# A change to a kernel

A Trainium2 kernel in raw Bass. Each change is traced through the code before it is run; then its result is given, and at the end why.

## The inputs

From the reference program:

~~~python
D_MODEL = 1024
BATCH = 1
SEQ = 256
DEPTH = 2
HEAD_DIM = 64
A_HEADS = 4
IDX_HEADS = 8
IDX_DIM = 64
DSA_TOPK_MAX = 256
DSA_IDX_SCALE = (IDX_HEADS ** -0.5) * (IDX_DIM ** -0.5)
B_HEADS = 4
MOBA_BLOCK = 256
MOBA_TOPK = 3
MOBA_Q_CHUNK = 64
C_HEADS = 8
Q_BLOCK = 128
D_FF = 2816
ROPE_THETA = 10000.0
RMS_EPS = 1e-6
A_WIDTH = A_HEADS * HEAD_DIM
B_WIDTH = B_HEADS * HEAD_DIM
C_WIDTH = C_HEADS * HEAD_DIM
MIX_WIDTH = A_WIDTH + B_WIDTH + C_WIDTH
IN_SIZES = (A_WIDTH, HEAD_DIM, HEAD_DIM, IDX_HEADS * IDX_DIM, IDX_DIM, IDX_HEADS,
            B_WIDTH, B_WIDTH, B_WIDTH,
            C_WIDTH, C_WIDTH, C_WIDTH, C_HEADS, C_WIDTH)
IN_WIDTH = sum(IN_SIZES)
CTX_LEN = 256
GRID_W = 64
N_EVEN = (DEPTH + 1) // 2
N_ODD = DEPTH // 2
EPS = 1e-6
ML_HEADS = 4
ML_DQK = 128
ML_DV = 128
ML_CHUNK = 64
ML_QK_W = ML_HEADS * ML_DQK
ML_W = ML_HEADS * ML_DV
ML_GATES = 4 * ML_HEADS
GLA_HEADS = 4
GLA_DK = 64
GLA_DV = 128
GLA_LR = 16
GLA_TAU = 16.0
GLA_CHUNK = 32
RW_HEAD = 64
def setup_inputs(seed=0):
    out = dict(first_inputs(seed))
    for name, value in second_inputs(seed + 1).items():
        if name != "x":
            out[name + "_2"] = value
    return out
def setup_inputs(seed=0):
    import zlib
    import numpy as np
    out = dict(_drawn_inputs(seed))
    spreads = {}
    factors = {'a_q_norm': 5.354,
     'a_k_norm': 4.771,
     'b_q_norm': 5.813,
     'b_k_norm': 6.247,
     'c_q_norm': 5.351,
     'c_k_norm': 4.983,
     'norm_g_2': 3.111,
     'ffn_conv_b_2': 8.0,
     'ev_conv_b_2': 200.0,
     'ev_gla_b_2': 5.902,
     'ev_head_g_2': 113.06,
     'rw_w1_2': 176.774,
     'rw_w2_2': 172.854,
     'rw_a0_2': 5.859,
     'rw_a1_2': 5.848,
     'rw_a2_2': 5.867,
     'rw_w0_2': 3.816}
    for name, (base, spread) in spreads.items():
        noise = np.random.default_rng([zlib.crc32(name.encode()), seed]).standard_normal(out[name].shape)
        drawn = base * np.exp(spread * noise) if base else spread * noise
        out[name] = jnp.asarray(drawn.astype(out[name].dtype))
    for name, factor in factors.items():
        out[name] = (out[name] * factor).astype(out[name].dtype)
    return out
~~~

## The kernel

This version passes the check below. Parts that the changes do not touch are left out, as marked.

~~~python
from contextlib import ExitStack
from collections import namedtuple
import numpy as np
import concourse.bass as bass
from concourse import mybir
F32 = mybir.dt.float32
F32R = mybir.dt.float32r
ALU = mybir.AluOpType
ACT = mybir.ActivationFunctionType
AX = mybir.AxisListType
E05 = float(np.exp(np.float64(-0.5)))
WS = 2048
# ... lines 13 to 15 left out
WHIGH = RING + NSLOT * WS
# ... lines 17 to 42 left out
        self.eng, self.step, self.steps, self.before = eng, step, 0, None
# ... lines 44 to 54 left out
class Vector(Line):
    def tt(self, o, a, b, op, then=None):
        self.turn()
        self.done(self.eng.tensor_tensor(o, a, b, op), then)
    def tsc(self, o, a, s1, s2, op0, op1, then=None):
        self.turn()
        if op1 is None:
            self.done(self.eng.tensor_scalar(o, a, s1, None, op0), then)
        else:
            self.done(self.eng.tensor_scalar(o, a, s1, s2, op0, op1), then)
    def stt(self, o, a, s, b, op0, op1, then=None):
        self.turn()
        self.done(self.eng.scalar_tensor_tensor(out=o, in0=a, scalar=s, in1=b, op0=op0, op1=op1), then)
    def copy(self, o, i, then=None):
        self.turn()
        self.done(self.eng.tensor_copy(o, i), then)
    def red(self, o, i, op, then=None):
        self.turn()
        self.done(self.eng.tensor_reduce(o, i, AX.X, op), then)
    def peak(self, o, i, then=None):
        self.turn()
        self.done(self.eng.tensor_reduce(o, i, AX.X, ALU.max, negate=True), then)
    def recip(self, o, i, then=None):
        self.turn()
        self.done(self.eng.reciprocal(o, i), then)
# ... lines 80 to 92 left out
    def act(self, o, i, f, then=None, bias=0.0, scale=1.0, total=None):
        self.turn()
        if total is None:
            self.done(self.eng.activation(o, i, f, bias=bias, scale=scale), then)
        else:
            self.done(self.eng.activation(o, i, f, bias=bias, scale=scale, accum_out=total), then)
    def copy(self, o, i, then=None, scale=1.0):
        self.turn()
        self.done(self.eng.activation(o, i, ACT.Copy, scale=scale), then)
class Pool(Line):
    def tt(self, o, a, b, op, then=None):
        self.turn()
        self.done(self.eng.tensor_tensor(o, a, b, op), then)
class Tensor:
    def __init__(self, eng):
        self.eng, self.taken = eng, [()] * 8
    def bank(self, b, *taken_by):
        for tick in self.taken[b]:
            self.eng.wait_ge(*tick)
        self.taken[b] = taken_by
    def mm(self, o, l, r, a, z, then=None):
        ins = self.eng.matmul(o, l, r, start=a, stop=z)
        if then is not None:
            ins.then_inc(*then.of.next(then.key))
    def tr(self, o, i, ident, then=None):
# ... lines 118 to 120 left out
def bc(ap, n):
    return ap.unsqueeze(2).to_broadcast([ap.shape[0], ap.shape[1], n])
# ... lines 123 to 198 left out
def program(nc, dr, out):
    ctx = ExitStack()
    with ctx:
# ... lines 202 to 205 left out
        def signal(name, keys):
            return Signal(sem(name), keys)
# ... lines 208 to 211 left out
        def bank(i):
            return psum[:, i, :]
# ... lines 214 to 218 left out
        small = sb("small", [128, 256])
# ... lines 220 to 222 left out
        SLAB = 43264
# ... lines 224 to 235 left out
        wide = at("wide", [128, SLAB - WHIGH], WHIGH)
# ... lines 237 to 244 left out
        ident = C("ident")
# ... lines 246 to 261 left out
        w_free = signal("w_free", [key for key, _, _ in plan])
# ... lines 263 to 265 left out
        for key, _, _ in plan:
# ... lines 267 to 274 left out
        def landed(key):
            return slot_in[slot_of[key]], slot_load[key]
        def raw(key):
            return ring[:, slot_of[key], 0:width[key]]
# ... lines 279 to 288 left out
        def split_act(A, key):
# ... lines 290 to 292 left out
            se.wait_ge(*landed(key))
# ... lines 294 to 306 left out
        def mms(T, specs, then=None):
            for n, (o, l, r, a, z) in enumerate(specs):
                T.mm(o, l, r, a, z, then if n == len(specs) - 1 else None)
        def trs(T, specs, then=None):
            for n, (o, i) in enumerate(specs):
                T.tr(o, i, ident, then if n == len(specs) - 1 else None)
# ... lines 313 to 346 left out
        XMAT = [wide[:, 4096 * (1 + i):4096 * (2 + i)] for i in range(2)]
        XT = wide[:, 25856:29952].rearrange("p (k t) -> p k t", k=8)
        x_whole = wide[:, 8192:10240].rearrange("p (k t) -> p k t", k=8)
        ntmp = sb("ntmp", [128, 256])
# ... lines 351 to 473 left out
        def ffn_pe(T, i):
# ... lines 475 to 480 left out
            for f in range(22):
                key = ("gu", i, f)
                te.wait_ge(*(w_lo[key] if is_split(key) else landed(key)))
# ... lines 484 to 717 left out
        TWO = range(2)
# ... lines 719 to 741 left out
        HEADS = ([("a", i, 4 + i // 2, i % 2, 19, V0) for i in range(4)]
# ... lines 743 to 782 left out
        def mod_pe(T, l, n, g):
            place, spad, _ = spare_of(l, n)
# ... lines 785 to 789 left out
            T.eng.wait_ge(*landed(key))
# ... lines 791 to 794 left out
        def mod_turn_pe(T, l, n):
            _, _, mrow = spare_of(l, n)
# ... lines 797 to 812 left out
        def mod_vectors(D, l, n):
            place, spad, _ = spare_of(l, n)
# ... lines 815 to 930 left out
        def scores_pe(T, l, it):
# ... lines 932 to 940 left out
            for a, hd in enumerate(heads):
                _, _, qi, half, ki, _ = HEADS[hd]
# ... lines 943 to 1246 left out
        def gate_of(q):
# ... lines 1248 to 1252 left out
            elif q[0] == "e":
                y, scr = YO[:, 0:2] if q[-1] else YO[:, 2:4], arena[:, 10256:10768]
            else:
                y, scr = RYO, wide[:, 20480:20992]
# ... lines 1257 to 1263 left out
        def gate_squares(A, q, n):
            dst, y, col, w, scr, sm, b = gate_of(q)
            if n:
                A.act(small[:, 216:217], ident[:, 0:1], ACT.Sqrt)
# ... lines 1268 to 1271 left out
        def gate_root(A, q):
            sm = gate_of(q)[5]
            A.eng.wait_ge(*gm_ok[q])
            A.act(sm[:, 8:10], sm[:, 8:10], ACT.Sqrt, gr_ok(q))
        def gate_pe(T, q):
            dst, y, col, w, scr, sm, b = gate_of(q)
            T.eng.wait_ge(*md_ok[1 if q[0] == "r" or q[1] == 5 else 0, 1 if q[0] == "c" else 0])
            for n in TWO:
                T.bank(b + n, gd_ok[q, n])
                for k in range(4):
                    T.mm(bank(b + n)[:, 128 * k:128 * k + 128], mD[:, col, 4 * n + k, w:w + 1].to_broadcast([128, 128]),
                         ident, True, True, gb_mm((q, n)) if k == 3 else None)
# ... lines 1284 to 1290 left out
        def gates_dve(D, qs):
            for q in qs:
                sm = gate_of(q)[5]
                D.eng.wait_ge(*gs_ok[q, 1])
                D.stt(sm[:, 4:6], sm[:, 0:2], 1e-6, sm[:, 2:4], ALU.add, ALU.add)
                D.recip(sm[:, 8:10], sm[:, 4:6], gm_ok(q))
                gate_mult(D, q, 1)
            for q in qs:
                dst, y, col, w, scr, sm, b = gate_of(q)
                D.eng.wait_ge(*gr_ok[q])
                for n in TWO:
                    for j in TWO:
                        d = dst[:, j, 512 * n:512 * n + 512]
                        D.stt(d, y[:, j, 512 * n:512 * n + 512], sm[:, 8 + j:9 + j], d, ALU.mult, ALU.add,
                              ga_ok((q, n)) if j else None)
        FOUR = range(4)
# ... lines 1307 to 1315 left out
        LA = wide[:, 2048 * SLOTS[0]:2048 * SLOTS[0] + 2048].rearrange("p (b n) -> p b n", b=4)
        MPF = [wide[:, 2048 * i:2048 * i + 2048] for i in SLOTS[1:]]
        LS1, LS2 = [x.rearrange("p (b n) -> p b n", b=4) for x in MPF]
        MPT = [x.rearrange("p (k t) -> p k t", k=4) for x in MPF]
        RM = [wide[:, 6144 + 512 * i:6656 + 512 * i] for i in TWO]
        GEXA, GEXB, GDX, GQTA, GQTB, GKTA, GKTB, GKZ, GATA, GATB, GQB, GKBT, CMT = [
            wide[:, 7168 + 512 * i:7680 + 512 * i] for i in range(13)]
        GEX, GQT, GKT, GAT = (GEXA, GEXB), (GQTA, GQTB), (GKTA, GKTB), (GATA, GATB)
        GSS = wide[:, 13824:14208]
# ... lines 1325 to 1334 left out
        SUMS = small[:, 0:32].rearrange("p (b h) -> p b h", h=8)
        ORD = ({0: 0, 1: 1, 2: 2, 3: 3}, {1: 0, 0: 1, 3: 2, 2: 3})
        DIAG = (C("U"), C("L"))
        bl = small[:, 64:68]
# ... lines 1339 to 1345 left out
        et_a = signal("et_a", [(n, tb) for n in FOUR for tb in FOUR])
        et_d = signal("et_d", FOUR)
        la_mm, la_ok = [signal(n, FOUR) for n in ("la_mm", "la_ok")]
# ... lines 1349 to 1392 left out
        def before_of(z, tb):
            return [kb for kb in FOUR if ORD[z][kb] <= ORD[z][tb]]
# ... lines 1395 to 1406 left out
        def ev_pe(T):
# ... lines 1408 to 1428 left out
            for n in range(5):
                w = 512 if n < 4 else 16
                for g in TWO:
# ... lines 1432 to 1434 left out
                    for tb in FOUR:
# ... lines 1436 to 1438 left out
                        c = slice(128 * tb, 128 * tb + 128)
                        for k in FOUR:
# ... lines 1441 to 1451 left out
            for tb in FOUR:
# ... lines 1453 to 1458 left out
            for k in range(8):
                T.bank(k, yl_ok[k])
                te.wait_ge(*yn_ok[k])
                trs(T, [(bank(k)[:, 128 * tb:128 * tb + 128], Y8[:, tb, 128 * k:128 * k + 128]) for tb in FOUR], yt_mm(k))
            for k in range(8):
                te.wait_ge(*yl_ok[k])
            for n in TWO:
                for g in TWO:
# ... lines 1467 to 1469 left out
                    for tb in FOUR:
# ... lines 1471 to 1473 left out
                        c = slice(128 * tb, 128 * tb + 128)
                        for k in FOUR:
# ... lines 1476 to 1484 left out
        def mlstm_pe(T):
            te = T.eng
            for t in range(4):
                for z in [x for x in TWO if t == x]:
# ... lines 1489 to 1492 left out
                    for tb in FOUR:
# ... lines 1494 to 1499 left out
                    for tb in FOUR:
                        T.mm(bank(6)[0:4, 128 * tb:128 * tb + 128], MG[:, tb, 8 * z:8 * z + 4], ident, True, True,
# ... lines 1502 to 1511 left out
            for j, ph in STEPS:
                if j < 8 and ph == 0:
                    hd, z, _ = stage_of(j)
# ... lines 1515 to 1517 left out
                    T.mm(bank(5), ident[0:4, hd:hd + 1].to_broadcast([4, 128]), RM[z][0:4, :], True, True, ml_mm(("bm", j)))
# ... lines 1519 to 1527 left out
                if 0 < j < 9 and ph == 3:
                    p = j - 1
                    hd, z, _ = stage_of(p)
# ... lines 1531 to 1541 left out
        def gates_turned(T, z, what):
# ... lines 1543 to 1552 left out
            trs(T, [(bank(b)[:, 4 * tb:4 * tb + 4], src[0:4, 128 * tb:128 * tb + 128]) for tb in FOUR], row_mm((z, what)))
        def mlstm_act(A):
# ... lines 1555 to 1561 left out
            for j, ph in STEPS:
# ... lines 1563 to 1579 left out
                if j % 2 and j < 9 and ph == 3:
                    p = j - 1
                    se.wait_ge(*ml_d["r", p])
                    for tb in FOUR:
# ... lines 1584 to 1596 left out
        def mlstm_dve(D):
            ve = D.eng
            for t in range(4):
                for z in [x for x in TWO if t == x + 1]:
# ... lines 1601 to 1603 left out
                    D.tsc(RM[z][0:4, :], RM[z][0:4, :], -1.0, None, ALU.mult, None, row_d((z, "neg")))
                for z in [x for x in TWO if t == x]:
# ... lines 1606 to 1608 left out
                    D.tt(RG[z][0:4, :], bank(6)[0:4, :], RB[z][0:4, :], ALU.subtract, row_d((z, "g")))
# ... lines 1610 to 1617 left out
            for j, ph in STEPS:
                if j < 8 and ph == 0:
# ... lines 1620 to 1622 left out
                    D.stt(ED.rearrange("p (b t) -> p b t", b=4), bm(STRICT[j % 2], 4), -1e30,
                          bank(5).rearrange("p (b t) -> p b t", b=4), ALU.mult, ALU.add, ml_d(("e", j)))
                if 0 < j < 9 and ph < 3:
# ... lines 1626 to 1628 left out
                    for n in ((0,), (1,), (2, 3))[ph]:
# ... lines 1630 to 1632 left out
                        D.stt(e, bank(6 + n % 2)[:, lo:hi], 128 ** -0.5, e, ALU.mult, ALU.mult, ml_d(("p", p, n)))
                if 0 < j < 9 and ph == 3:
                    p = j - 1
                    hd, z, _ = stage_of(p)
# ... lines 1637 to 1642 left out
                    D.stt(dn[:, 4:8], dn[:, 0:4], -1.0, dn[:, 0:4], ALU.mult, ALU.max)
                    D.tt(dn[:, 4:8], dn[:, 4:8], em[:, 16 * z + hd:16 * z + 16:4], ALU.max)
                    D.recip(dn[:, 8:12], dn[:, 4:8], None if z else ml_d(("r", p)))
                    for tb in FOUR if z else ():
                        y = Y8[:, tb, 128 * hd:128 * hd + 128]
                        D.stt(y, bank(6 + tb // 2)[:, 256 * (tb % 2):256 * (tb % 2) + 128], dn[:, 8 + tb:9 + tb], y,
                              ALU.mult, ALU.add, ml_d(("y", p)) if tb == 3 else None)
                if j > 1 and j % 2 and ph == 1:
                    hd = j // 2 - 1
                    ve.wait_ge(*ml_a["sq", hd])
                    D.red(SUMS[:, :, hd], q8[:, hd, :].rearrange("p (b d) -> p b d", b=4), ALU.add, ml_d(("rd", hd)))
# ... lines 1654 to 1662 left out
        def gla_pe(T):
            te = T.eng
            for t in TICKS:
                if t < 28:
# ... lines 1667 to 1670 left out
                    for c in FOUR:
                        T.mm(bank(0)[:, 128 * c:128 * c + 128], LA[:, c, 256 * z + 128 * hp:256 * z + 128 * hp + 128], w,
                             True, True, gl_mm(("dx", t)) if c == 3 else None)
                for u in unit_at(t, 10):
                    z, v0 = u // 2, 256 * (u % 2)
                    te.wait_ge(*gl_d["st", u])
                    for a in TWO:
                        te.wait_ge(*gl_a["hi", u, a])
                        T.bank(3 + a, gl_d["y", u, a] if z else gl_a["y", u])
                        for n, c in enumerate(chunk_order(z)):
                            s = slice(128 * c, 128 * c + 128)
                            T.mm(bank(3 + a)[:, s], GAT[a][:, s], GV[:, c, v0 + 128 * a:v0 + 128 * a + 128], n == 0, False)
                    for n, c in list(enumerate(chunk_order(z)))[1:]:
                        s = slice(128 * c, 128 * c + 128)
                        for a in TWO:
                            r = slice(64 * a, 64 * a + 64)
                            T.mm(bank(3 + a)[:, s], GQB[r, s], GSS[r, 128 * n - 128:128 * n], False, False,
                                 gl_mm(("os", u)) if n == 3 and a else None)
                for u in unit_at(t, 11):
                    v0 = 256 * (u % 2)
                    te.wait_ge(*gl_d["cm", u])
                    for a in TWO:
                        for c in FOUR:
                            for g in FOUR:
                                r = slice(32 * g, 32 * g + 32)
# ... lines 1696 to 1711 left out
        def scores(T, i):
# ... lines 1713 to 1716 left out
            rows = [slice(64 * a, 64 * a + 64) for a in TWO]
            if kind == "ek":
                te.wait_ge(*gl_d["kt", i])
                T.bank(2, gl_a["kbt", u])
                trs(T, [(bank(2)[:, 128 * c:128 * c + 128], k[:, 128 * c:128 * c + 128]) for c in FOUR], gl_mm(("kbt", u)))
            elif kind == 4:
                for a in TWO:
                    T.bank(3 + a, gl_a["hi", u, a])
                    T.mm(bank(3 + a), ident[0:4, 8:9].to_broadcast([4, 128]), cst[0:4, 0:512], True, False)
# ... lines 1726 to 1728 left out
            if kind > 2:
                m = 16 << (kind - 2)
                for c in FOUR:
# ... lines 1732 to 1736 left out
            elif kind == 2:
                for c in FOUR:
                    for g in FOUR:
# ... lines 1740 to 1744 left out
            else:
# ... lines 1746 to 1748 left out
                for c in FOUR:
                    for g in FOUR:
# ... lines 1751 to 1800 left out
        def decayed(D, i):
# ... lines 1802 to 1813 left out
            elif kind == "eb":
# ... lines 1815 to 1818 left out
            elif kind == 0:
# ... lines 1820 to 1822 left out
            elif kind == 1:
# ... lines 1824 to 1833 left out
        def gla_dve(D):
            ve = D.eng
            D.fill(GKZ, 0.0)
            for t in TICKS:
                for u in unit_at(t, 5):
                    ve.wait_ge(*gl_mm["dx", t])
                    D.tsc(GDX, bank(0), 1360.0, -1360.0, ALU.min, ALU.max, gl_d(("cl", t)))
# ... lines 1841 to 1847 left out
                for u in unit_at(t, 6):
# ... lines 1849 to 1852 left out
                    for n in (1, 2):
                        c = chunk_order(u // 2)[n]
                        D.stt(GSS[:, 128 * n:128 * n + 128], GSS[:, 128 * n - 128:128 * n], bl[:, c:c + 1],
# ... lines 1856 to 1874 left out
                for u in unit_at(t, 13):
                    if u > 1:
                        ve.wait_ge(*gl_a["sq", u])
                        D.red(SUMS[:, :, 2 * u:2 * u + 2], squares_of(u), ALU.add, gl_d(("rd", u)))
# ... lines 1879 to 1883 left out
        def log_parts(i):
# ... lines 1885 to 1887 left out
            return (MG[:, :, 8 * z + 4:8 * z + 8],
                    small[:, 128 + 32 * z:144 + 32 * z].rearrange("p (b n) -> p b n", b=4),
                    small[:, 144 + 32 * z:160 + 32 * z].rearrange("p (b n) -> p b n", b=4))
        def ev_act(A):
            se = A.eng
            norm_act(A, ("e", 0))
            for c in range(13):
# ... lines 1895 to 1899 left out
                elif c < 12:
# ... lines 1901 to 1911 left out
            for n in range(5):
                split_on(split_act, A, ("evt", n, 0))
                for tb in FOUR if n < 4 else ():
# ... lines 1915 to 1919 left out
                    elif n == 1:
                        A.act(MOG[:, tb, 0:512], p, ACT.Sigmoid, then)
                    elif n == 2:
# ... lines 1923 to 1934 left out
            A.act(small[:, 216:217], ident[:, 0:1], ACT.Sqrt)
            split_act(A, ("evo", 1, 0))
            se.wait_ge(*ym_ok[0])
            A.act(small[:, 96:128], small[:, 96:128], ACT.Sqrt, yq_ok(0))
# ... lines 1939 to 1955 left out
        def ev_dve(D):
# ... lines 1957 to 1959 left out
            for c in range(13):
                if c < 8:
# ... lines 1962 to 1964 left out
                    D.stt(y[:, :, 1:256], x[:, :, 0:255], cw[:, 0, c:c + 1], y[:, :, 1:256], ALU.mult, ALU.add)
                    D.stt(y[:, :, 0:255], x[:, :, 1:256], cw[:, 2, c:c + 1], y[:, :, 0:255], ALU.mult, ALU.add, ef_d(c))
# ... lines 1967 to 1978 left out
            for tb in FOUR:
# ... lines 1980 to 1982 left out
            for tb in FOUR:
# ... lines 1984 to 1987 left out
            for i in range(3):
                x, a, b = log_parts(i)
                D.stt(a, x, -1.0, x, ALU.mult, ALU.min, lsn_d(i))
            for i in range(3):
                x, a, b = log_parts(i)
                ve.wait_ge(*lsn_a[i])
                D.stt(x, x, 0.0, a, ALU.min, ALU.subtract, lsn_ok(i))
            both(gla_dve(D), mlstm_dve(D))
            D.tsc(small[:, 32:64], small[:, 0:32], 1.0 / 128, 1e-6, ALU.mult, ALU.add)
            D.recip(small[:, 96:128], small[:, 32:64], ym_ok(0))
            root = small[:, 96:128].rearrange("p (b h) -> p b h", h=8)
            ve.wait_ge(*yq_ok[0])
            for k in range(10):
                if k < 8:
                    y = Y8[:, :, 128 * k:128 * k + 128]
                    D.tt(y, y, bc(root[:, :, k], 128), ALU.mult, yn_ok(k))
                if k > 1:
                    ve.wait_ge(*yh_ok[k - 2])
                    D.stt(xl(512)[:, k - 2, :], bank(k - 2), P("hg2")[:, k - 2:k - 1], xh(512)[:, k - 2, :].bitcast(F32),
                          ALU.mult, ALU.subtract, yl_ok(k - 2))
# ... lines 2008 to 2019 left out
        XX = wide[:, 0:4096].rearrange("p (k t) -> p k t", k=8)
        XM = [x.rearrange("p (k t) -> p k t", k=8) for x in XMAT]
        XMH = [XMAT[0][:, 2048 * i:2048 * i + 2048].rearrange("p (k t) -> p k t", k=8) for i in range(2)]
        K, KK, AK = [wide[:, 12288 + 4096 * i:16384 + 4096 * i].rearrange("p (k t) -> p k t", k=8) for i in range(3)]
        TH, GS, TA = wide[:, 24576:25088], wide[:, 25088:25344], wide[:, 25344:25856]
        R = hc[:, :, :].rearrange("p b (k t) -> p (b k) t", t=256)
        BV = XMAT[0][:, 0:2048].rearrange("p (k t) -> p k t", k=8)
        YZ = XMAT[0][:, 2048:4096].rearrange("p (c k v) -> p c k v", c=4, k=8)
        VZ = XMAT[1].rearrange("p (c k v) -> p c k v", c=8, k=8)
        VT = wide[:, 25856:29952].rearrange("p (k t) -> p k t", k=8)
        SQUARES = [wide[:, 29952 + 512 * i:30464 + 512 * i] for i in range(6)]
        ROOTS = wide[0:16, 25344:25856]
        LW = wide[:, 0:4096].rearrange("p (b n) -> p b n", b=4)
        RYO = wide[:, 12288:14336].rearrange("p (b n) -> p b n", b=2)
        mu = P("mu").rearrange("p (i k) -> p i k", i=6)
        kv = P("kv").rearrange("p (i k) -> p i k", i=3)
        okv = small[:, 64:72]
        PC = small[:, 96:112]
# ... lines 2038 to 2042 left out
        eye = C("eye")
        hs = C("hs")
        PAIR = eye.unsqueeze(1).unsqueeze(1).to_broadcast([128, 2, 4, 64])
        lx = P("lnx").rearrange("p (i k) -> p i k", i=2)
        LEAD = 6
        spare = [[x, 0] for x in [wide[:, 25344:33024]] + [ring[:, i, :] for i in range(3)]]
# ... lines 2049 to 2058 left out
        STFT, SIT, SUT, SATB, SRAB, SKA, SRH = [[blocks(2) for _ in TWO] for _ in range(7)]
        SE13 = [unit(2).rearrange("p (k t) -> p k t", k=4) for _ in TWO]
        SAL, SBE, SE2, SLT, SMJ, STD, SMT, SWW, SUS = [[blocks() for _ in TWO] for _ in range(9)]
# ... lines 2062 to 2065 left out
        ITEMS = [(tb, g) for tb in FOUR for g in TWO]
# ... lines 2067 to 2080 left out
        LWS = [(z, tb, n) for z in TWO for tb in FOUR for n in TWO]
        lw_mm = signal("lw_mm", [x for x in LWS if x[1:] != (3, 1)])
        lw_ok = signal("lw_ok", LWS)
        def chunk(n):
            return n if n < 8 else (3, 2, 1, 0, 7, 6, 5, 4)[n - 8]
        def late(n):
            return chunk(n) >= 4
# ... lines 2088 to 2105 left out
                    + [(n, "rab")] * (new and late(n)) + [(n, "q4")] * new)
        ROUNDS = range(17)
        def scan_keys(names):
            return [key for n in ROUNDS for key in names(n)]
        sc_mm = [signal(f"sc_mm{g}", scan_keys(mm_names)) for g in TWO]
# ... lines 2111 to 2119 stand in the diff
                  "fab": "fab", "m4": "m4"}
        order_of = scan_keys(mm_names)
        bank_no = [{key: 4 * g + n % 4 for n, key in enumerate(order_of)} for g in TWO]
        def scan_bank(g, key):
            return bank(bank_no[g][key])
# ... lines 2125 to 2128 left out
        def decay_item_pe(T, z, tb, n, b):
            te = T.eng
            key = ("rw2", z)
            te.wait_ge(*landed(key))
            w = raw(key)
            s = slice(64 * z, 64 * z + 64)
# ... lines 2135 to 2147 left out
        def scan_pe(T, g):
# ... lines 2149 to 2153 left out
            mm, a_, d_, p_ = sc_mm[g], sc_a[g], sc_d[g], sc_p[g]
            def take(key):
                T.bank(bank_no[g][key], a_[key[0], BY_ACT[key[1]]] if key[1] in BY_ACT else d_[key])
            def quarters(o, terms, then=None):
                for a in FOUR:
                    for k, (l, r) in enumerate(terms):
                        for i in TWO:
                            p = slice(64 * i, 64 * i + 64)
# ... lines 2162 to 2170 left out
            for n in ROUNDS:
                new, old, m = n < 16, n > 0, n - 1
                ka, rh = SKA[g][:, n % 2], SRH[g][:, n % 2]
                values = VZ[:, chunk(m), 4 * g:4 * g + 4, :] if old else None
# ... lines 2175 to 2177 left out
                if new:
                    z, c = n // 8, chunk(n)
                    te.wait_ge(*lw_ok[z, 3, 1])
                    take((n, "cum"))
                    r = slice(64 * (c % 2), 64 * (c % 2) + 64)
                    o = scan_bank(g, (n, "cum")).rearrange("p (k t) -> p k t", k=4)
                    for a in FOUR:
# ... lines 2185 to 2188 left out
                if old:
# ... lines 2190 to 2196 left out
                if old:
                    te.wait_ge(*a_[m, "w"])
# ... lines 2199 to 2204 left out
                if old:
                    te.wait_ge(*a_[m, "us"])
                    if late(m):
                        te.wait_ge(*d_[m, "rab"])
                        one((m, "y"), (SRAB[g][:, 1], values), (SRH[g][:, m % 2], state), (SRAB[g][:, 0], us))
                    if feeds(m):
# ... lines 2211 to 2216 stand in the diff
                yield
                if new:
                    te.wait_ge(*d_[n, "it"])
                    te.wait_ge(*a_[n, "n2"])
# ... lines 2221 to 2223 left out
                if new:
                    te.wait_ge(*a_[n, "n4"])
# ... lines 2226 to 2228 left out
                if new:
                    te.wait_ge(*d_[n, "p"])
                    one((n, "f0"), (tf, eye))
# ... lines 2232 to 2234 left out
                for lev in (2, 3):
                    if new:
                        te.wait_ge(*a_[n, f"m{lev}"])
# ... lines 2238 to 2241 left out
                        elif late(n):
                            pair((n, "rab"), (al, rh), (be, rh))
                    yield
                    if new:
                        te.wait_ge(*d_[n, f"q{lev}"])
                        te.wait_ge(*p_[n, f"mj{lev}"])
                        one((n, f"m{lev + 1}"), (mj, tf))
                        if lev == 2 and feeds(n):
                            pair((n, "fab"), (al, eye), (be, eye))
                    yield
# ... lines 2252 to 2257 stand in the diff
            e13, e2, lt, ww, us = [x[g] for x in (SE13, SE2, SLT, SWW, SUS)]
            uu, tq = SUT[g][:, 0], SUT[g][:, 1]
            mm, a_, d_, p_ = sc_mm[g], sc_a[g], sc_d[g], sc_p[g]
            def take(o, key, scale=1.0):
                se.wait_ge(*mm[key])
                A.copy(o, single(g, key), a_(key), scale=scale)
            def take_both(o, key):
                se.wait_ge(*mm[key])
                A.copy(o, double(g, key), a_(key))
            for n in ROUNDS:
                new, old, m = n < 16, n > 0, n - 1
                if n == 8 and g == 0:
                    decay_act(A, 1)
                if new:
                    se.wait_ge(*mm[n, "cum"])
                    if old:
# ... lines 2274 to 2276 left out
                    A.act(e13, b3, ACT.Exp, a_((n, "e13")))
                    A.act(e2, b3[:, :, 0:64], ACT.Exp, a_((n, "e2")), scale=-1.0)
                if old:
                    take(ww, (m, "w"))
                yield
                if old:
                    take(us, (m, "us"), -1.0)
                yield
                if new:
                    se.wait_ge(*d_[n, "tft"])
# ... lines 2287 to 2293 stand in the diff
                if new:
                    take(tq, (n, "n4"))
                yield
                yield
# ... lines 2298 to 2312 left out
        def scan_pool(G, g):
            ge = G.eng
            hs = slice(4 * g, 4 * g + 4)
            mm, a_, d_, p_ = sc_mm[g], sc_a[g], sc_d[g], sc_p[g]
            for n in ROUNDS:
                new = n < 16
                yield
                if new:
                    z, c = n // 8, chunk(n)
                    ge.wait_ge(*a_[n, "e2"])
                    if n:
                        ge.wait_ge(*mm[n - 1, "q4"])
                    G.tt(SBE[g], K[:, hs, 64 * c:64 * c + 64], SE2[g], ALU.mult, None if late(n) else p_((n, "br")))
                    if late(n):
                        G.tt(SRH[g][:, n % 2], R[:, hs, 64 * c - 256:64 * c - 192], SE13[g][:, :, 0:64], ALU.mult,
# ... lines 2328 to 2330 left out
                if new:
                    ge.wait_ge(*a_[n, "lta"])
# ... lines 2333 to 2350 left out
        def scan_dve(D, g):
# ... lines 2352 to 2354 left out
            hs = slice(4 * g, 4 * g + 4)
            s4 = ST[:, hs, :]
            mm, a_, d_, p_ = sc_mm[g], sc_a[g], sc_d[g], sc_p[g]
            for n in ROUNDS:
                new, old, m = n < 16, n > 0, n - 1
                if new:
                    z, c = n // 8, chunk(n)
                    tok = slice(64 * c, 64 * c + 64)
                    pc = PC[:, 8 * (n % 2) + 4 * g:8 * (n % 2) + 4 * g + 4]
                yield
                if new:
                    ve.wait_ge(*a_[n, "e2"])
                    D.tt(SAL[g], AK[:, hs, tok], e2, ALU.mult)
                    D.tt(SKA[g][:, n % 2], KK[:, hs, tok], e13[:, :, 64:128], ALU.mult, d_((n, "ak")))
                    D.copy(pc, e13[:, :, 0 if z else 63], d_((n, "pc")))
                yield
                if new:
                    ve.wait_ge(*mm[n, "lta"])
                    D.tt(tft, double(g, (n, "lta")), over(near[:, z:z + 2, :]), ALU.mult, d_((n, "tft")))
                    D.tt(it, PAIR, tft, ALU.subtract, d_((n, "it")))
                if old and late(m):
                    ve.wait_ge(*mm[m, "y"])
                    y = YZ[:, chunk(m) - 4, hs, :]
# ... lines 2378 to 2381 left out
                if old and feeds(m):
                    ve.wait_ge(*mm[m, "s"])
                    po = bc(PC[:, 8 * (m % 2) + 4 * g:8 * (m % 2) + 4 * g + 4], 64)
                    if m % 8 == 0:
                        D.tt(s4, single(g, (m, "s")), po, ALU.mult, d_((m, "s")))
                    else:
# ... lines 2388 to 2393 stand in the diff
                    D.tt(it[:, 1], it[:, 1], single(g, (n, "n3")), ALU.add, d_((n, "n3")))
                yield
                if new:
                    ve.wait_ge(*mm[n, "p"])
                    D.tt(tft[:, 1], it[:, 1], single(g, (n, "p")), ALU.add, d_((n, "p")))
                yield
                yield
                for lev in (2, 3):
                    if new:
# ... lines 2403 to 2407 left out
                        elif late(n):
# ... lines 2409 to 2417 left out
        def lead(one, other):
            for _ in range(LEAD):
                next(one)
            both(one, other)
        def tile_done(i, k):
            return w_free["rkv", i, k // 2] if k % 2 else rw_mm["rkv"[i], k]
        def low_rank(T, i):
            name, rows, b = LOW[i]
            te = T.eng
            te.wait_ge(*landed((name,)))
            te.wait_ge(*mix_ok[i])
            w = raw((name,))
# ... lines 2430 to 2434 left out
        def feature(T, i, k, x, cols, taken):
            key = ("rkv", i, k // 2)
            T.eng.wait_ge(*landed(key))
            w = raw(key)
# ... lines 2439 to 2443 left out
        def head_sums(T, k):
# ... lines 2445 to 2448 left out
            T.mm(bank(6)[0:16, :], hs[:, 14 - 2 * k:30 - 2 * k], SQUARES[k % 6], k == 0, k == 7, rw_mm(("kk", k)))
        def rwkv_pe(T):
# ... lines 2451 to 2455 left out
            te.wait_ge(*landed(key))
            te.wait_ge(*rw_act["low", 4])
            w = raw(key)
# ... lines 2459 to 2473 left out
            for k in range(8):
# ... lines 2475 to 2477 left out
                for j in (2 * k - 8, 2 * k - 7) if k > 3 else ():
                    T.bank(4 + j % 4, n4_ok[j])
                    for a in TWO:
                        T.mm(bank(4 + j % 4)[64 * a:64 * a + 64, :], ident[0:16, 2 * j + a:2 * j + a + 1].to_broadcast([16, 64]),
# ... lines 2482 to 2487 left out
            for i, (tb, g) in enumerate(ITEMS):
                decay_item_pe(T, 0, tb, g, 4 + i % 4)
                T.bank(i % 2, rw_dve["vz", i], vz_a[i])
                trs(T, [(bank(i % 2)[:, 128 * a:128 * a + 128], VT[:, 4 * g + a, 128 * tb:128 * tb + 128]) for a in FOUR],
                    rw_mm(("vz", i)))
                T.bank(2 + i % 2, rw_dve["bv", i])
                te.wait_ge(*rw_dve["rk", i])
# ... lines 2495 to 2512 stand in the diff
                    te.wait_ge(*landed(key))
                    w = raw(key)
                    for tb in TWO:
                        b = 2 * n + tb
# ... lines 2517 to 2526 stand in the diff
                key = ("rkv", i, k // 2)
                if k % 2 == 0:
                    T.eng.wait_ge(*landed(key))
                w = raw(key)
# ... lines 2531 to 2535 left out
        def rwkv_act(A):
# ... lines 2537 to 2543 left out
            for k in range(8):
                se.wait_ge(*tile_done(1, k))
                A.act(KK[:, k, :], bank(k % 4), ACT.Identity, scale=kv[:, 0, k:k + 1])
# ... lines 2547 to 2551 left out
            A.act(small[:, 216:217], ident[:, 0:1], ACT.Sqrt)
            se.wait_ge(*rw_mm["kk", 7])
            A.act(ROOTS, bank(6)[0:16, :], ACT.Sqrt, rw_act(("root", 0)))
# ... lines 2555 to 2557 left out
            for k in (0, 2, 4, 6):
                se.wait_ge(*tile_done(2, k))
                A.copy(VT[:, k, :], bank(k % 4), rw_act(("v", k)))
            A.act(small[:, 216:217], ident[:, 0:1], ACT.Sigmoid)
            for i, (tb, g) in enumerate(ITEMS):
# ... lines 2563 to 2571 stand in the diff
                se.wait_ge(*wo_mm[n])
                A.copy(RYO[:, 0, 512 * n:512 * n + 512], bank(2 * n), wo_a(n))
                gate_squares(A, ("r", 0), n)
            gate_root(A, ("r", 0))
        def low_act(A, i):
# ... lines 2577 to 2580 left out
            elif i == 5:
                A.act(GS, bank(b)[:, 0:256], ACT.Sigmoid, rw_act(("low", i)))
            else:
                A.copy(TA[0:64, :], bank(b)[0:64, :], rw_act(("low", i)))
        def value_rows(line, i, cc, then):
            tb, g = ITEMS[i]
            p4 = bank(i % 2).rearrange("p (k d) -> p k d", k=4)
            for a in TWO:
                line.copy(VZ[64 * a:64 * a + 64, 2 * tb + cc, 4 * g:4 * g + 4, :], p4[64 * cc:64 * cc + 64, :, 64 * a:64 * a + 64],
                          then if a else None)
        def mix(D, i, to, lo=0):
            for k in range(8):
                D.stt(to[:, k, :], XX[:, k, lo:512], mu[:, i, k:k + 1], XT[:, k, lo:512], ALU.mult, ALU.add,
# ... lines 2594 to 2597 left out
        def unit_keys(D, j):
            D.eng.wait_ge(*rw_mm["kb", j])
            D.tt(KK[:, j, :], KK[:, j, :], bank(4 + j % 4), ALU.mult)
            D.tt(AK[:, j, :], AK[:, j, :], KK[:, j, :], ALU.mult, n4_ok(j))
        def rwkv_dve(D):
# ... lines 2603 to 2608 left out
            D.tsc(XX, XT, -1.0, None, ALU.mult, None)
            for q, n in enumerate((1, -1, 1, -1)):
                a, b = max(n, 0), 256 + min(n, 0)
                d = XX[:, 2 * q:2 * q + 2, a:b]
                D.tt(d, d, XT[:, 2 * q:2 * q + 2, a - n:b - n], ALU.add)
            for q, n in ((2, 64), (3, -64)):
                a, b = 256 + max(n, 0), 512 + min(n, 0)
                d = XX[:, 2 * q:2 * q + 2, a:b]
                D.tt(d, d, XT[:, 2 * q:2 * q + 2, a - n:b - n], ALU.add)
            for c in FOUR:
                d, s = [x[:, c, 256:512].rearrange("p (r c) -> p r c", r=4) for x in (XX, XT)]
# ... lines 2620 to 2623 left out
            D.tsc(okv, kv[:, 1, :], -1.0, 1.0, ALU.mult, ALU.add)
# ... lines 2625 to 2628 left out
            for k in range(8):
                ve.wait_ge(*rw_act["kk", k])
                D.tsc(K[:, k, :], AK[:, k, :], kv[:, 1, k:k + 1], okv[:, k:k + 1], ALU.mult, ALU.add)
# ... lines 2632 to 2638 left out
            D.tsc(ROOTS, ROOTS, 1e-12, None, ALU.max, None)
            D.recip(ROOTS, ROOTS, rq_ok(0))
# ... lines 2641 to 2654 left out
            for k in range(8):
                D.stt(BV[:, k, :], R[:, k, :], kv[:, 2, k:k + 1], K[:, k, 256:512], ALU.mult, ALU.mult, rw_dve(("rk", k)))
# ... lines 2657 to 2659 left out
            for i in range(8):
                ve.wait_ge(*rw_mm["vz", i])
                value_rows(D, i, 1, rw_dve(("vz", i)))
                if i == 0:
# ... lines 2664 to 2693 stand in the diff
                D.copy(RYO[:, 1, 512 * n:512 * n + 512], bank(2 * n + 1), wo_d(n))
                if n == 0:
                    gate_mult(D, ("r", 0), 0)
            gates_dve(D, GATES[4:5])
        block = ctx.enter_context(nc.Block())
        @block.tensor
        def _(eng):
# ... lines 2701 to 2715 left out
        def _(eng):
# ... lines 2717 to 2732 left out
        def _(eng):
# ... lines 2734 to 2737 left out
            D.tt(pick, ident[:, 0:2], ident[:, 32:34], ALU.add)
            for i in (64, 96):
                D.tt(pick, pick, ident[:, i:i + 2], ALU.add)
# ... lines 2741 to 2752 left out
        def _(eng):
# ... lines 2754 to 2764 left out
            lead(scan_pool(G, 0), scan_pool(G, 1))
        @block.sync
        def _(eng):
            eng.dma_start(cst[:, :], dr["cst"]).then_inc(ld_cst, 16)
            eng.dma_start(prm[:, :], dr["prm"]).then_inc(ld_prm, 16)
            eng.dma_start(cx[:, 0:CXA], dr["cxa"]).then_inc(ld_cx, 16)
            eng.dma_start(h[:, :, :], dr["x"]).then_inc(ld_x, 16)
            eng.dma_start(hc[:, :, :], dr["ctx"]).then_inc(ld_ctx, 16)
            for key, src, w in plan:
# ... lines 2774 to 2780 stand in the diff
            eng.wait_ge(stored, 16)
def constants():
    i = np.arange(128)[:, None]
    j = np.arange(128)[None, :]
    out = {}
    out["ident"] = (i == j)
# ... lines 2787 to 2811 left out
def tile_nk(w, widths, order=None):
    K, N = w.shape
# ... lines 2814 to 2824 left out
def tile_col(w, cb=128):
    K, N = w.shape
# ... lines 2827 to 2855 left out
def kernel(**inputs):
    import concourse.bacc as _bacc
    from concourse.bass_utils import run_bass_kernel_spmd as _run
# ... lines 2859 to 2887 left out
def more_constants(out):
# ... lines 2889 to 2898 left out
    for name, parts in (("near", [near, near.T, near]), ("ms", [p < q, p > q]), ("mi", [p <= q, p >= q]),
                        ("joins", joins + [x.T for x in joins]), ("eye", [p == q])):
        out[name] = np.tile(np.concatenate(parts, 1), (2, 1))
    s = np.arange(32)[None, :]
    out["hs"] = (s == 14 + i // 64)
# ... lines 2904 to 2921 left out
def more_layout(a, x):
# ... lines 2923 to 2934 left out
    a["rg2"] = x["rw_g2_2"][0]
# ... lines 2936 to 2962 left out
CB = {k: CONST.pop(k) for k in ("tri2", "near", "ms", "mi", "bones", "joins", "eye", "hs")}
# ... lines 2964 to 2969 left out
~~~

## The check

Each version is built for the chip and then run in the instruction-level simulator with its race detector on. The run must end, and the outputs must be finite and agree with the reference within bounds. A version can fail by a data race, a semaphore race, a deadlock, NaN or inf, wrong values, a read of memory that it has not written, or a refusal by the build. The simulator fills memory that was never written with NaN and refuses most reads of bytes that still belong to an earlier tile.

## Change 1, to the kernel above

~~~diff
--- before.py
+++ after.py
@@ -2111,9 +2111,10 @@
         sc_a = [signal(f"sc_a{g}", scan_keys(act_names)) for g in TWO]
         sc_d = [signal(f"sc_d{g}", scan_keys(dve_names)) for g in TWO]
         sc_p = [signal(f"sc_p{g}", [(n, x) for n in range(16) for x in ("br", "mj1", "mj2", "mj3")]) for g in TWO]
-        on_ok, onr_ok, onn_ok = [signal(n, [0]) for n in ("on_ok", "onr_ok", "onn_ok")]
+        on_ok, onr_ok, onn_ok = [signal(n, TWO) for n in ("on_ok", "onr_ok", "onn_ok")]
         yt2_mm, rg_mm, yg_ok = [signal(n, range(8)) for n in ("yt2_mm", "rg_mm", "yg_ok")]
         yc_ok = signal("yc_ok", range(8))
+        NM, NV, NR = [x.rearrange("p (c k) -> p c k", c=4) for x in (small[:, 0:32], small[:, 32:64], small[:, 112:144])]
         wo_mm = signal("wo_mm", TWO)
         wo_a, wo_d = [signal(n, TWO) for n in ("wo_a", "wo_d")]
         BY_ACT = {"cum": "e2", "w": "w", "us": "us", "lta": "lta", "n2": "n2", "n4": "n4", "f0": "f0", "m2": "m2", "m3": "m3",
@@ -2211,6 +2212,10 @@
                         te.wait_ge(*a_[m, "fab"])
                         one((m, "s"), (SATB[g][:, 1], values), (SATB[g][:, 0], us))
                 yield
+                if n == 16:
+                    yield
+                    yield
+                    return
                 if new:
                     te.wait_ge(*d_[n, "tft"])
                     pair((n, "n2"), (tt_, tf), (tf, tt_))
@@ -2252,6 +2257,39 @@
                 if new:
                     te.wait_ge(*a_[n, "m4"])
                     one((n, "q4"), (uu, tt_))
+                yield
+        def turned_pe(T, k):
+            g = k // 4
+            w = raw(("rg2",))
+            b = 4 * g + k % 2
+            T.bank(b, yc_ok[k])
+            T.eng.wait_ge(*onn_ok[g])
+            for c in FOUR:
+                for i in TWO:
+                    p = slice(64 * i, 64 * i + 64)
+                    T.mm(bank(b)[p, 64 * c:64 * c + 64], YZ[p, c, k, :], eye[p, :], True, True,
+                         yt2_mm(k) if c == 3 and i else None)
+            T.eng.wait_ge(*landed(("rg2",)))
+            T.bank(b + 2, yg_ok[k])
+            T.mm(bank(b + 2)[:, 0:256], w[:, 128 * k:128 * k + 128], GS, True, True,
+                 w_free(("rg2",)) if k == 7 else rg_mm(k))
+        def outputs_pe(T, g):
+            yield from scan_pe(T, g)
+            for k in range(4 * g, 4 * g + 4):
+                turned_pe(T, k)
+                yield
+        def outputs_act(A, g):
+            yield from scan_act(A, g)
+            for _ in FOUR:
+                yield
+        def outputs_dve(D, g):
+            yield from scan_dve(D, g)
+            for k in range(4 * g, 4 * g + 4):
+                y = KK[:, k, 0:256]
+                D.eng.wait_ge(*yt2_mm[k])
+                D.stt(y, bank(4 * g + k % 2)[:, 0:256], lx[:, 0, k:k + 1], BV[:, k, :], ALU.mult, ALU.add, yc_ok(k))
+                D.eng.wait_ge(*(w_free[("rg2",)] if k == 7 else rg_mm[k]))
+                D.tt(y, y, bank(4 * g + 2 + k % 2)[:, 0:256], ALU.mult, yg_ok(k))
                 yield
         def scan_act(A, g):
             se = A.eng
@@ -2287,7 +2325,15 @@
                     if old:
                         se.wait_ge(*p_[m, "mj3"])
                     A.copy(lt, double(g, (n, "lta"))[:, 0], a_((n, "lta")))
-                yield
+                if n == 16 and g == 0:
+                    A.act(small[:, 216:217], ident[:, 0:1], ACT.Sqrt)
+                yield
+                if n == 16:
+                    yield
+                    se.wait_ge(*on_ok[g])
+                    A.act(NR[:, :, 4 * g:4 * g + 4], NR[:, :, 4 * g:4 * g + 4], ACT.Sqrt, onr_ok(g))
+                    yield
+                    return
                 if new:
                     take_both(SUT[g], (n, "n2"))
                 yield
@@ -2388,6 +2434,25 @@
                         D.tt(s4, s4, single(g, (m, "s")), ALU.add)
                         D.tt(s4, s4, po, ALU.mult, d_((m, "s")))
                 yield
+                if m >= 12:
+                    c = chunk(m) - 4
+                    y, s, a = YZ[:, c, hs, :], ntmp[:, :].rearrange("p (k v) -> p k v", k=4), NM[:, c, hs]
+                    D.red(a, y, ALU.add)
+                    D.stt(y, bc(a, 64), -1.0 / 64, y, ALU.mult, ALU.add)
+                    D.tt(s, y, y, ALU.mult)
+                    D.red(NV[:, c, hs], s, ALU.add)
+                elif old and m < 8 and g == 0:
+                    D.tsc(BV[:, m, :], BV[:, m, :], lx[:, 1, m:m + 1], None, ALU.add, None)
+                if n == 16:
+                    D.tsc(NV[:, :, hs], NV[:, :, hs], 1.0 / 64, 64e-5, ALU.mult, ALU.add)
+                    D.recip(NR[:, :, hs], NV[:, :, hs], on_ok(g))
+                    yield
+                    ve.wait_ge(*onr_ok[g])
+                    for c in FOUR:
+                        y = YZ[:, c, hs, :]
+                        D.tt(y, y, bc(NR[:, c, hs], 64), ALU.mult, onn_ok(g) if c == 3 else None)
+                    yield
+                    return
                 yield
                 if new:
                     ve.wait_ge(*mm[n, "n3"])
@@ -2495,18 +2560,8 @@
                 T.mm(bank(2 + i % 2)[:, 0:256], bones, BV[:, i, :], True, True, rw_mm(("bv", i)))
             te.wait_ge(*rw_dve["bv", 7])
             te.wait_ge(*vz_a[7])
-            lead(scan_pe(T, 0), scan_pe(T, 1))
-            te.wait_ge(*onn_ok[0])
-            te.wait_ge(*landed(("rg2",)))
-            w = raw(("rg2",))
-            for k in range(8):
-                T.bank(k % 4, yc_ok[k])
-                trs(T, [(bank(k % 4)[0:64, 128 * c:128 * c + 128], YZ[:, c, k, :]) for c in FOUR], yt2_mm(k))
-                T.bank(4 + k % 4, yg_ok[k])
-                T.mm(bank(4 + k % 4)[:, 0:256], w[:, 128 * k:128 * k + 128], GS, True, True,
-                     w_free(("rg2",)) if k == 7 else rg_mm(k))
+            lead(outputs_pe(T, 0), outputs_pe(T, 1))
             gate_pe(T, ("r", 0))
-            te.wait_ge(*yg_ok[7])
             for n in TWO:
                 for g in TWO:
                     key = ("rwo", n, g)
@@ -2517,10 +2572,12 @@
                         if g == 0:
                             T.bank(b, wo_d[n] if tb else wo_a[n])
                         for k in FOUR:
+                            if n == 0 and tb == 0:
+                                te.wait_ge(*yg_ok[4 * g + k])
                             then = None
                             if k == 3:
                                 then = w_free(key) if tb else wo_mm(n) if g else None
-                            T.mm(bank(b), XT[:, 4 * g + k, 128 * tb:128 * tb + 128], w[:, 512 * k:512 * k + 512],
+                            T.mm(bank(b), KK[:, 4 * g + k, 128 * tb:128 * tb + 128], w[:, 512 * k:512 * k + 512],
                                  g == 0 and k == 0, g == 1 and k == 3, then)
         def features(T, i, x, lo, done, taken_d, taken_a):
             for k in range(8):
@@ -2563,9 +2620,7 @@
                 decay_item_act(A, 0, tb, g, 4 + i % 4)
                 se.wait_ge(*rw_mm["vz", i])
                 value_rows(A, i, 0, vz_a(i))
-            lead(scan_act(A, 0), scan_act(A, 1))
-            se.wait_ge(*on_ok[0])
-            A.act(small[:, 112:144], small[:, 112:144], ACT.Sqrt, onr_ok(0))
+            lead(outputs_act(A, 0), outputs_act(A, 1))
             se.wait_ge(*yg_ok[7])
             split_three(split_act, A, 4)
             for n in TWO:
@@ -2664,30 +2719,7 @@
                     ve.wait_ge(*rw_act["v", 6])
                 ve.wait_ge(*rw_mm["bv", i])
                 D.tt(BV[:, i, :], bank(2 + i % 2)[:, 0:256], VT[:, i, 256:512], ALU.mult, rw_dve(("bv", i)))
-            lead(scan_dve(D, 0), scan_dve(D, 1))
-            Y3 = YZ.rearrange("p c k v -> p (c k) v")
-            S3 = wide[:, 0:2048].rearrange("p (n v) -> p n v", v=64)
-            a_, b_, c_ = small[:, 0:32], small[:, 32:64], small[:, 112:144]
-            D.red(a_, Y3, ALU.add)
-            D.tsc(a_, a_, 1.0 / 64, None, ALU.mult, None)
-            D.tt(Y3, Y3, bc(a_, 64), ALU.subtract)
-            D.tt(S3, Y3, Y3, ALU.mult)
-            D.red(a_, S3, ALU.add)
-            D.tsc(b_, a_, 1.0 / 64, 64e-5, ALU.mult, ALU.add)
-            D.recip(c_, b_, on_ok(0))
-            ve.wait_ge(*onr_ok[0])
-            D.tt(Y3, Y3, bc(c_, 64), ALU.mult, onn_ok(0))
-            for k in range(8):
-                ve.wait_ge(*yt2_mm[k])
-                p4 = bank(k % 4)[0:64, :].rearrange("p (c h t) -> p c h t", c=4, h=2)
-                y = XT[:, k, 0:256]
-                for a in TWO:
-                    D.copy(y[64 * a:64 * a + 64, :].rearrange("p (c t) -> p c t", c=4), p4[:, :, a, :],
-                           yc_ok(k) if a else None)
-                D.tsc(y, y, lx[:, 0, k:k + 1], lx[:, 1, k:k + 1], ALU.mult, ALU.add)
-                D.tt(y, y, BV[:, k, :], ALU.add)
-                ve.wait_ge(*(w_free[("rg2",)] if k == 7 else rg_mm[k]))
-                D.tt(y, y, bank(4 + k % 4)[:, 0:256], ALU.mult, yg_ok(k))
+            lead(outputs_dve(D, 0), outputs_dve(D, 1))
             split_three(split_dve, D, 4)
             for n in TWO:
                 ve.wait_ge(*w_free["rwo", n, 1])
@@ -2774,7 +2806,8 @@
                 if key in slot_before:
                     eng.wait_ge(*w_free[slot_before[key]])
                 if key in AFTER_SCAN:
-                    eng.wait_ge(*on_ok[0])
+                    for g in TWO:
+                        eng.wait_ge(*sc_mm[g][15, "y"])
                 eng.dma_start(raw(key), src).then_inc(slot_in[slot_of[key]], 16)
             eng.wait_ge(*ga_ok[("c", 5, 0), 1])
             eng.dma_start(out, h[:, :, :]).then_inc(stored, 16)
~~~

### Trace

1. Hunks in order.
 - Signals: `on_ok`, `onr_ok`, `onn_ok` get keys 0 and 1. `NM`, `NV`, `NR` are views of `small` columns 0:32, 32:64 and 112:144.
 - `scan_pe`: round 16 ends early after two more yields.
 - New functions: `turned_pe` (banks 4g+k%2 and the one two above), and the generators `outputs_pe`, `outputs_act`, `outputs_dve` (writes `KK[:, k, 0:256]`).
 - `scan_act`: Sqrt warm-up and a per-group root.
 - `scan_dve`: per-chunk normalisation with scratch `ntmp`, and the bias folded into `BV`.
 - `rwkv_pe`: old turn block removed, waits on `yg_ok` moved, lhs is `KK` instead of `XT`.
 - `rwkv_act` and `rwkv_dve`: old blocks removed.
 - Sync queue: `AFTER_SCAN` loads wait on both groups' `(15, "y")`.

2. Interleave arithmetic. The printed PE round has yields after `y`, `n2`, `n3`, the next stage, `f0`, two in each of two levels, and one after `q4`. DVE and ACT print two yields before the one at the `y` stage. Taking PE the same, a round is 12 steps, so rounds 0 to 15 are steps 1 to 192. Round 16 is 193 (`w`), 194 (`us`), 195 (`y`), 196, 197, and `turned_pe(T, 0)` is issued in step 198. With `LEAD = 6`, group 1 runs step s after group 0 runs s+6. Some PE lines here are left out, so a shift of one step is possible.

3. Do the per-group signals form a cycle? DVE step 196 does `D.recip(NR..., on_ok(g))`. ACT step 197 does `se.wait_ge(*on_ok[g])` then Sqrt with `onr_ok(g)`. DVE step 197 waits on `onr_ok[g]` and signals `onn_ok(g)`. PE step 198 waits on `onn_ok[g]`. The group 1 work ahead on each queue is at most step 191 and needs peers' steps no later than its own. Those are issued on each queue before the blocking step or directly behind satisfied ones. DVE at 197 has issued group 1 up to 190, and ACT ahead of its 197 needs only 190. No cycle.

4. Increment order. `on_ok(0)` is issued at 196 and `on_ok(1)` six steps later. PE issues k=0..3 at steps 198 to 201 of group 0, and k=4 at group 1's step 198, which follows group 0's 204th slot. So `yt2_mm`, `rg_mm`, `yc_ok` and `yg_ok` go 0 to 7 in order. For k=7 `w_free(("rg2",))` takes the place of `rg_mm`, and the DVE wait chooses the same one.

5. Does `rg2` arrive in time? `turned_pe(T, 0)` executes `T.eng.wait_ge(*landed(("rg2",)))` at step 198. Group 1's `(15, "y")` is its step 195, issued after group 0's 201. An `AFTER_SCAN` load waits for `sc_mm[1][15, "y"]`. If `rg2`, or a key ahead of it on the sync queue, is in `AFTER_SCAN`, PE blocks before issuing the matmul that the queue needs: a deadlock. The definition of `AFTER_SCAN` is left out. Evidence from sizes: `wide` must reach column 33024 (`wide[:, 25344:33024]`), and 43264 − 33024 = 10240 = 5·2048, so there is room for five slots of 2048 if `RING` is 0. The scan borrows `ring[:, i, :]` for i = 0..2. That would leave two slots, for `("rw2", 1)`, which the scan itself needs at n=8, and plausibly `rg2`. The reading that `rg2` is resident is likelier, but unproven.

6. Is it safe to load ring slots after `(15, "y")`? The matmul reads `SRAB`, `SRH`, `us` and values last, and matmuls complete in program order by the Trainium skill's "TensorE: Matmul & The Clock Gate". Before it PE waited for `us`, `d_ rab`, the `q` levels and `mj3`. The DVE copy of `pc` from `SE13` comes before `tft`, which PE waits for, so it is covered too. The new `ntmp` scratch is not in the ring. Whether `feeds(15)` holds is not printed; as the last chunk it feeds nothing.

7. Normalisation by hand. n=13: m=12, chunk 7, c=3. n=16: m=15, chunk 4, c=0. Every late chunk's second direction was added in the preceding stage, so YZ is complete. `NM[:, c, hs]` is [128,4] against y [128,4,64]. y becomes y − sum/64, and its squares are summed into `NV`. After the last chunk `NV/64 + 64e-5`, reciprocal and Sqrt give the old factor. All four c values are written before `D.tsc(NV[:, :, hs], ...)`. `PC` is columns 96:112 and `NR` starts at 112. `okv` is at 64. No overlap.

8. Group interference in `NR`: ACT's root for group 0 and DVE's reciprocal for group 1 touch different columns, and DVE has already passed `onr_ok[0]`. `ntmp` is used only by DVE here, and `Line.turn` governs its instructions in series. Its body is left out.

9. Bias: `BV[:, m, :]` receives lx[1] for m = 0..7 with g = 0, once each, long before k=0 uses it. Then y = turned·lx[0] + BV, times the gate: the old formula.

10. Turning. YZ rows are 64·head + token, as the removed `(c h t)` view showed. The new matmul takes K=64 tokens and M=64 values with `eye[p, :]`, giving out[64i+v, 64c+t]. `eye` is tiled to 128 rows. The halves write different quadrants of the bank, so different row tiles do not meet in a bank × quadrant, as the Trainium skill's "PSUM — Partial Sum Buffer" requires. The groups complete at once, so cleared bits lose nothing. Only one operand of each DVE instruction is in PSUM.

11. Banks: k=0 uses 0 and 2, k=1 uses 1 and 3, k=2 returns to 0 after `yc_ok[0]` and to 2 after `yg_ok[0]`. `T.bank` also waits for the scan's last consumers. Group 1 stays in 4 to 7. The gate and `rwo` go through `T.bank` as well.

12. `KK` as destination: its columns 16384:20480 are clear of `RYO` (12288:14336), of the squares scratch (20480:20992) and of scratch starting at 25344. The old `XT` would have lain inside live scan scratch of group 1. Readers of `KK` in the scan are DVE `SKA` products of its own group, finished at n=15. `GS` ends at 25344. In `rwo`, `te.wait_ge(*yg_ok[4 * g + k])` precedes each first read. Where `split_three` writes is left out; an overlap with `KK` cannot be excluded.

13. ACT: the Sqrt warm-up at group 0's step 195 comes after group 1's last Exp (step 181, issued after group 0's 187). Only copies remain, so tables do no harm.

14. Weighing. The printed arithmetic, banks, order and signals hold. The riskiest new access is the PE wait for `rg2` while group 1's scan is unfinished, a deadlock if that load is held back. Next is `KK` against the unseen split destination. The reused data itself is closed by `te.wait_ge(*yg_ok[4 * g + k])`. The forecast is a pass, with deadlock as the main alternative.

Verdict before the run: it passes the check (chance of passing: 74 in 100).

### Result

The version passed the check. It also gave the right result on a Trainium2 chip.

## Why change 1 passed

A near version failed with a data race:

~~~text
RaceCondition: Single-core race (core 0)
WRITE(wide_57) without proper synchronization with prior op READ(wide_57) which is PE instruction #18002, but this WRITE is only synchronized with PE instructions through #18000.
Prior Instruction I-21025 :  PE Matmult wait:S[sc_a1]>=187 out=[dt.float32@psum_set+2048:[[4096, 64], [1, 64]]] in=[dt.float32@wide_57_set+25856:[[33024, 64], [1, 64]], dt.float32@wide_57_set+27904:[[33024, 64], [1, 64]]] start_tensor_calc=True stop_tensor_calc=True tile_size=(64, 64) tile_position=(0, 0) 
[cut]
~~~

From that version to this one:

~~~diff
--- before.py
+++ after.py
@@ -2286,5 +2286,5 @@
             yield from scan_dve(D, g)
             for k in range(4 * g, 4 * g + 4):
-                y = XT[:, k, 0:256]
+                y = KK[:, k, 0:256]
                 D.eng.wait_ge(*yt2_mm[k])
                 D.stt(y, bank(4 * g + k % 2)[:, 0:256], lx[:, 0, k:k + 1], BV[:, k, :], ALU.mult, ALU.add, yc_ok(k))
@@ -2578,5 +2578,5 @@
                             if k == 3:
                                 then = w_free(key) if tb else wo_mm(n) if g else None
-                            T.mm(bank(b), XT[:, 4 * g + k, 128 * tb:128 * tb + 128], w[:, 512 * k:512 * k + 512],
+                            T.mm(bank(b), KK[:, 4 * g + k, 128 * tb:128 * tb + 128], w[:, 512 * k:512 * k + 512],
                                  g == 0 and k == 0, g == 1 and k == 3, then)
         def features(T, i, x, lo, done, taken_d, taken_a):
~~~

The easiest place to break is where group 0's output tail now runs beside group 1's scan. `lead(outputs_dve(D, 0), outputs_dve(D, 1))` issues group 0's `D.stt(y, ...)` while PE still runs the end of group 1's round 15 and its round 16: by the trace's step count group 0's step 198 (k = 0) is followed by group 1's step 192, the last of round 15. So `y` must avoid every buffer that group 1 still reads. `y = KK[:, k, 0:256]` does: `KK` is `wide` 16384:20480, below the scratch `wide[:, 25344:33024]`. Group 0 writes only k = 0 to 3. Scan readers of `KK` are the `SKA` products; group 1 takes k = 4 to 7, and group 0's own last read of tokens 0:256 is chunk 0, round 11.

The near version wrote `XT[:, k, 0:256]`, starting at 25856, inside that scratch. Its message names a PE matmul waiting on `sc_a1`, reading `wide` at 25856 and 27904 and writing at 2048, which is bank 4 and belongs to group 1. The write was synchronised only through PE #18000, the read is #18002. The writer is not named; likely it is group 0's k = 0 `D.stt`. `yt2_mm[0]` does not cover a later group 1 matmul. In the starting kernel `XT` was safe because the output loop began after both scans, behind `onn_ok(0)`. The deciding rule comes from the message: an engine's compute write must be synchronised with every earlier read of its bytes by another engine.

The trace in hindsight. Step 12 decided it: it placed `KK` at 16384:20480 and said `XT` "would have lain inside live scan scratch of group 1", which is the near version's fault. Step 14 nevertheless ranked the `rg2` wait first, as a guess. Recounted: 43264 − 33024 = 10240, and the message confirms the width 33024; steps 181, 195 and 198 follow from 12-step rounds; chunks 7 and 4 go with rounds 12 and 15.

Step 2 (step count), step 3 (peers' steps), step 5 (`AFTER_SCAN`, `RING`), step 6 (`feeds`), step 8 (`Line.turn`) and step 12 (`split_three`) rest on left-out lines. The pass settles the doubts about an `rg2` deadlock and a `split_three` overlap in the simulator, and the chip run gave the right result.

To carry over. When a tail of one group is moved to run beside another group's scan, compare the column range of each tail destination with the scratch that the other group still reads, because the old barrier after both scans no longer protects it.
